# A change to a kernel

A Trainium2 kernel in raw Bass. Each change is traced through the code before it is run; then its result is given, and at the end why.

## The inputs

From the reference program:

~~~python
D_MODEL = 1024
BATCH = 1
SEQ = 256
DEPTH = 2
N_A_LAYERS = DEPTH // 2
N_B_LAYERS = DEPTH - N_A_LAYERS
N_DENSE = (DEPTH + 1) // 2
N_MOE = DEPTH // 2
D_RNN = D_MODEL
N_LRU_BLOCKS = 8
LRU_BW = D_RNN // N_LRU_BLOCKS
CONV_W = 4
LRU_C = 8.0
N_HEADS = 16
HEAD_DIM = 64
D_ATTN = N_HEADS * HEAD_DIM
Q_BLOCK = 128
D_FF = 2816
N_EXPERTS = 8
TOP_K = 2
D_EXP = 3584
EPS = 1e-6
kernel_name = "yoco_rglru_fox_moe_hybrid"
_drawn_inputs = setup_inputs
def setup_inputs(seed: int = 0) -> dict:
    key = jax.random.key(seed)
    ks = jax.random.split(key, 24)
    f32 = jnp.float32
    def nrm(k, shape, fan_in):
        return jax.random.normal(k, shape, f32) * (fan_in ** -0.5)
    x = jax.random.normal(ks[0], (BATCH, SEQ, D_MODEL), f32)
    norm_g = 1.0 + 0.02 * jax.random.normal(ks[1], (DEPTH, 2, D_MODEL), f32)
    lru_w_in = nrm(ks[2], (N_A_LAYERS, D_MODEL, 2 * D_RNN), D_MODEL)
    lru_conv_w = nrm(ks[3], (N_A_LAYERS, CONV_W, D_RNN), CONV_W)
    lru_conv_b = 0.02 * jax.random.normal(ks[4], (N_A_LAYERS, D_RNN), f32)
    lru_gate_w = nrm(ks[5], (N_A_LAYERS, 2, N_LRU_BLOCKS, LRU_BW, LRU_BW), LRU_BW)
    lru_gate_b = 0.1 * jax.random.normal(ks[6], (N_A_LAYERS, 2, D_RNN), f32)
    u = jax.random.uniform(ks[7], (N_A_LAYERS, D_RNN), f32, minval=0.9, maxval=0.999)
    s = u ** (1.0 / LRU_C)
    lru_lambda = jnp.log(s) - jnp.log1p(-s)
    lru_w_out = nrm(ks[8], (N_A_LAYERS, D_RNN, D_MODEL), D_RNN)
    kv_norm_g = 1.0 + 0.02 * jax.random.normal(ks[9], (D_MODEL,), f32)
    w_kvf = nrm(ks[10], (D_MODEL, 2 * D_ATTN + N_HEADS), D_MODEL)
    b_f = 3.0 + 0.5 * jax.random.normal(ks[11], (N_HEADS,), f32)
    fox_w_qg = nrm(ks[12], (N_B_LAYERS, D_MODEL, 2 * D_ATTN), D_MODEL)
    fox_w_o = nrm(ks[13], (N_B_LAYERS, D_ATTN, D_MODEL), D_ATTN)
    mlp_w_gu = nrm(ks[14], (N_DENSE, D_MODEL, 2 * D_FF), D_MODEL)
    mlp_w_down = nrm(ks[15], (N_DENSE, D_FF, D_MODEL), D_FF)
    moe_router = nrm(ks[16], (N_MOE, D_MODEL, N_EXPERTS), D_MODEL)
    moe_w_gu = nrm(ks[17], (N_MOE, N_EXPERTS, D_MODEL, 2 * D_EXP), D_MODEL)
    moe_w_down = nrm(ks[18], (N_MOE, N_EXPERTS, D_EXP, D_MODEL), D_EXP)
    final_norm_g = 1.0 + 0.02 * jax.random.normal(ks[19], (D_MODEL,), f32)
    return {"x": x, "norm_g": norm_g, "lru_w_in": lru_w_in, "lru_conv_w": lru_conv_w,
            "lru_conv_b": lru_conv_b, "lru_gate_w": lru_gate_w, "lru_gate_b": lru_gate_b,
            "lru_lambda": lru_lambda, "lru_w_out": lru_w_out, "kv_norm_g": kv_norm_g,
            "w_kvf": w_kvf, "b_f": b_f, "fox_w_qg": fox_w_qg, "fox_w_o": fox_w_o,
            "mlp_w_gu": mlp_w_gu, "mlp_w_down": mlp_w_down, "moe_router": moe_router,
            "moe_w_gu": moe_w_gu, "moe_w_down": moe_w_down, "final_norm_g": final_norm_g}
def setup_inputs(seed=0):
    import zlib
    import numpy as np
    out = dict(_drawn_inputs(seed))
    spreads = {}
    factors = {'kv_norm_g': 3.728, 'final_norm_g': 2.83}
    for name, (base, spread) in spreads.items():
        noise = np.random.default_rng([zlib.crc32(name.encode()), seed]).standard_normal(out[name].shape)
        drawn = base * np.exp(spread * noise) if base else spread * noise
        out[name] = __import__('jax').numpy.asarray(drawn.astype(out[name].dtype))
    for name, factor in factors.items():
        out[name] = (out[name] * factor).astype(out[name].dtype)
    return out
~~~

## The kernel

This version passes the check below. Parts that the changes do not touch are left out, as marked.

~~~python
from contextlib import ExitStack
import concourse.bass as bass
from concourse import mybir
P = 128
D = 1024
T = 256
NT = T // P
KD = D // P
NHEADS = 16
HD = D // NHEADS
D_FF = 2816
D_EXP = 3584
NE = 8
EPS = 1e-6
# ... lines 15 to 17 left out
UW = 2048
RAW = 6
SPL = 3
LEAD = SPL - 1
HALF = D // 2
PS = 4
NPH = NHEADS // 2
# ... lines 25 to 27 left out
U_K = U_FF + 3 * PAIRS
U_V, U_Q, U_G, U_O = U_K + 4, U_K + 8, U_K + 12, U_K + 16
U_MOE = U_O + 4
JU = 42
J6 = JU // RAW
NPAIR = 4
WIDE = 1024
G_AT, U_AT, D_AT = (0, 8, 20, 32), (4, 12, 24, 34), (16, 28, 36, 40)
GU_UNITS, D_UNITS = (4, 4, 4, 2), (4, 4, 4, 2)
T_AT = (11, 23, 33, 38)
TOK_AFTER = 38
TOK_LOAD_AT = 10
ROWS = 2 * NE * P
# ... lines 41 to 46 stand in the diff
                lru_w_out, kv_norm_g, w_kvf, b_f, fox_w_qg, fox_w_o, mlp_w_gu, mlp_w_down,
                moe_router, moe_w_gu, moe_w_down, final_norm_g, out):
    f32, f32r, bf16, i32 = mybir.dt.float32, mybir.dt.float32r, mybir.dt.bfloat16, mybir.dt.int32
    ALU, ACT, AX = mybir.AluOpType, mybir.ActivationFunctionType, mybir.AxisListType
    ctx = ExitStack()
    with ctx:
        def sb(name, shape, dt=f32, into=ctx):
            return into.enter_context(nc.sbuf_tensor(name, shape, dt))
        def sem(name):
            return ctx.enter_context(nc.semaphore(name))
        raw = sb("raw", [P, RAW, UW])
        w_hi = sb("w_hi", [P, SPL, UW], f32r)
        w_lo = sb("w_lo", [P, SPL, UW], f32r)
        act_hi = sb("act_hi", [P, KD, T], f32r)
        act_lo = sb("act_lo", [P, KD, T], f32r)
        alt_hi = sb("alt_hi", [P, KD, T], f32r)
        alt_lo = sb("alt_lo", [P, KD, T], f32r)
        x = sb("x", [P, NT, D])
        xs = sb("xs", [P, NT, D])
        ident = sb("ident", [P, P])
        ones = sb("ones", [P, T])
        upto = sb("upto", [P, P])
        before = sb("before", [P, P])
        mask2 = sb("mask2", [P, 2 * P])
        iota = sb("iota", [P, P])
        rows = sb("rows", [P, P])
        cols = sb("cols", [P, R_END])
        wf_raw = sb("wf_raw", [P, KD, NHEADS])
# ... lines 75 to 87 stand in the diff
        half_gb = sb("half_gb", [P, 2 * KD])
        negmax = sb("negmax", [P, PS, NT])
        psums = sb("psums", [P, PS, NT])
        pinv = sb("pinv", [P, PS, NT])
# ... lines 92 to 98 stand in the diff
        row_i = sb("row_i", [P, 2, NT], i32)
        prod = sb("prod", [P, 2, NT, NE])
        gate_t = sb("gate_t", [P, 2, NT])
        first_row = sb("first_row", [P, NT, NE])
        zeros = sb("zeros", [P, D])
        njobs_f = sb("njobs_f", [P, 2])
        last_pair = sb("last_pair", [P, 1], i32)
        slot_l = sb("slot_l", [P, NT])
        gate_l = sb("gate_l", [P, NT])
        scrap = sb("scrap", [P, 1])
# ... lines 109 to 117 left out
        with ExitStack() as att:
            k_T = sb("k_T", [P, KD, T], f32, att)
# ... lines 120 to 122 left out
            c_neg = sb("c_neg", [P, T], f32r, att)
            c_sel = sb("c_sel", [P, NPH, P], f32r, att)
# ... lines 125 to 130 stand in the diff
            silu = sb("silu", [P, WIDE], f32, ffn)
# ... lines 132 to 134 left out
            sel = sb("sel", [P, NT, P], f32r, ffn)
            sel_f = sb("sel_f", [P, NT, P], f32, ffn)
            sel_T = sb("sel_T", [P, T], f32r, ffn)
            gfin_bc = sb("gfin_bc", [P, D], f32, ffn)
            gmoe_bc = sb("gmoe_bc", [P, D], f32, ffn)
            xs_g = sb("xs_g", [P, NT, D], f32, ffn)
        banks2 = [ctx.enter_context(nc.psum_tensor(f"bank{2 * i}_{2 * i + 1}", [P, WIDE], f32)) for i in range(4)]
# ... lines 142 to 146 left out
        bank = [banks2[i // 2][:, (i % 2) * 512:(i % 2 + 1) * 512] for i in range(8)]
# ... lines 148 to 150 left out
        hi_done, lo_done, unit_used = sem("hi_done"), sem("lo_done"), sem("unit_used")
# ... lines 152 to 156 left out
        small_hi, small_lo = sem("small_hi"), sem("small_lo")
        lam_abs, lam_exp = sem("lam_abs"), sem("lam_exp")
        sq_act, sq_dve, msq_ready, rstd_ready, xs_ready = (sem(n) for n in ("sq_act", "sq_dve", "msq_ready", "rstd_ready", "xs_ready"))
        norm_T, act_hi_done, act_lo_done = sem("norm_T"), sem("act_hi_done"), sem("act_lo_done")
        link_v = sem("link_v")
        tap_ready, xc_ready, gates_done, half_ready = (sem(n) for n in ("tap_ready", "xc_ready", "gates_done", "half_ready"))
        sig_done, loga_ready, decay_done, bx_done, sqrt_done, gelu_done = (sem(n) for n in ("sig_done", "loga_ready", "decay_done", "bx_done", "sqrt_done", "gelu_done"))
        yl_ready, alt_hi_done, alt_lo_done, x_added = (sem(n) for n in ("yl_ready", "alt_hi_done", "alt_lo_done", "x_added"))
        silu_done, h_done, hid_hi_done, hid_lo_done = (sem(n) for n in ("silu_done", "h_done", "hid_hi_done", "hid_lo_done"))
# ... lines 166 to 173 stand in the diff
        sell_built, sell_T, selT_ready, yhi_done, ylo_done, scattered = (sem(n) for n in ("sell_built", "sell_T", "selT_ready", "yhi_done", "ylo_done", "scattered"))
        y_back = [[sem(f"y_back{t}{c}") for c in range(2)] for t in range(NT)]
        e_silu, e_h, e_T, e_hid_hi, e_hid_lo = (sem(n) for n in ("e_silu", "e_h", "e_T", "e_hid_hi", "e_hid_lo"))
        x_final, out_ready = sem("x_final"), sem("out_ready")
# ... lines 178 to 254 left out
        def _(pool):
# ... lines 256 to 271 left out
            def norm_scale(n):
                pool.wait_ge(sq_act, n + 1)
                pool.wait_ge(sq_dve, n + 1)
                g.tensor_scalar(msq[:, n, :], ss[:, n, :], 1.0 / D, EPS, ALU.mult, ALU.add).then_inc(msq_ready, 1)
                pool.wait_ge(msq_ready, n)
                g.tensor_tensor(rstd[:, n, :], msq[:, n, :], neghalf[:], ALU.pow).then_inc(rstd_ready, 1)
# ... lines 278 to 289 left out
                pool.dma_start(tok_rows[b * P:(b + 1) * P, :], zeros[:]).then_inc(tok_blank, 16)
# ... lines 291 to 302 stand in the diff
            pool.wait_ge(xsg_ready, NT)
# ... lines 304 to 311 left out
            g.tensor_tensor(zeros[:, 0:2], neghalf[:], neghalf[:], ALU.add).then_inc(y_most_stored, 1)
            pool.wait_ge(y_most_stored, 1)
            for t in range(NT):
# ... lines 315 to 321 stand in the diff
            def split_hi(u, n=0):
                act.wait_ge(raw_full[u % RAW], raw_count(u, n))
                if not (isinstance(n, int) and u + RAW * n < SPL):
                    act.wait_ge(unit_used, units(u, n) - SPL + 1)
                a.activation(w_hi[:, u % SPL, :], raw[:, u % RAW, :], ACT.Copy).then_inc(hi_done, 1)
            def squares(n):
                a.activation(xs[:, 0, :], x[:, 0, :], ACT.Square, accum_out=ss[:, n, 0:1]).then_inc(sq_act, 1)
            def norm_hi(m, gain, hi, lo_before=None):
                for c in range(KD):
                    if lo_before is not None:
                        if c % 2 == 0:
                            act.wait_ge(act_lo_done, lo_before + c + 2)
                    elif c % 2 == 0:
                        act.wait_ge(norm_T, 4 * m + c // 2 + 1)
                    a.activation(hi[:, c, :], bank[c // 2][:, (c % 2) * T:(c % 2 + 1) * T], ACT.Copy,
                                 scale=cols[:, gain + c:gain + c + 1]).then_inc(act_hi_done, 1)
# ... lines 338 to 413 left out
            split_hi(10)
            gated_hi(2)
# ... lines 416 to 422 stand in the diff
            act.wait_ge(x_added, 3)
            squares(1)
# ... lines 425 to 506 left out
            out_gate(NPH - 1)
            probs_T(NPH - 1)
# ... lines 509 to 536 stand in the diff
                if p:
                    act.wait_ge(e_h, NPAIR * j + p)
                n = 256 * GU_UNITS[p]
                a.activation(silu[:, 0:n], banks2[0][:, 0:n], ACT.Silu).then_inc(e_silu, 1)
# ... lines 541 to 544 left out
            def expert_pair(i, final):
                a.activation(scrap[:], ident[:, 0:1], ACT.Silu)
                for b in range(2):
# ... lines 548 to 568 left out
                    else:
                        act.wait_ge(y_stored, 16 * j + 1)
                        act.wait_ge(y_blank, 16 * (ROWS // P))
                        a.activation(y_sb[:], banks2[2][:], ACT.Copy).then_inc(y_free, 1)
# ... lines 573 to 586 stand in the diff
            chain = [0]
            def link(ins):
                chain[0] += 1
                ins.then_inc(link_v, 1)
                dve.wait_ge(link_v, chain[0])
            def split_lo(u, n=0):
                dve.wait_ge(hi_done, units(u, n) + 1)
                v.tensor_tensor(w_lo[:, u % SPL, :], raw[:, u % RAW, :], w_hi[:, u % SPL, :].bitcast(f32),
                                ALU.subtract).then_inc(lo_done, 1)
            def squares(n):
                v.tensor_tensor_reduce(out=xs[:, 1, :], in0=x[:, 1, :], in1=x[:, 1, :], scale=1.0, scalar=0.0,
                                       op0=ALU.mult, op1=ALU.add, accum_out=ss[:, n, 1:2]).then_inc(sq_dve, 1)
            def scale_x(n):
                dve.wait_ge(rstd_ready, n + 1)
                for t in range(NT):
                    v.tensor_scalar(xs[:, t, :], x[:, t, :], rstd[:, n, t:t + 1], None, ALU.mult).then_inc(xs_ready, 1)
            def norm_lo(i, gain, hi, lo, chunks=range(KD)):
                for c in chunks:
                    if c % 2 == 0:
                        dve.wait_ge(act_hi_done, KD * i + c + 2)
                    v.scalar_tensor_tensor(out=lo[:, c, :], in0=bank[c // 2][:, (c % 2) * T:(c % 2 + 1) * T],
                                           scalar=cols[:, gain + c:gain + c + 1], in1=hi[:, c, :].bitcast(f32),
                                           op0=ALU.mult, op1=ALU.subtract).then_inc(act_lo_done, 1)
# ... lines 610 to 624 left out
            def add_to_x(count_sem, banks, halves=(0, 1)):
                for t in range(NT):
                    for half in halves:
                        part = x[:, t, HALF * half:HALF * half + HALF]
                        v.tensor_tensor(part, part, banks(t, half), ALU.add).then_inc(count_sem, 1)
# ... lines 630 to 722 left out
            for e in range(NE):
                v.memset(first_row[:, :, e:e + 1], float(P * e))
            link(v.memset(head_1[:], 0.0))
# ... lines 726 to 734 stand in the diff
            add_to_x(x_added, lambda t, half: bank[2 * half + t][:], (0,))
            split_lo(13)
            dve.wait_ge(unit_used, U_OUT + 4)
# ... lines 738 to 809 left out
            def norms(i):
                b = 2 * (i % 2)
                dve.wait_ge(p_exp, 4 * i + 4)
                link(v.reciprocal(pinv[:, b:b + 2, :], psums[:, b:b + 2, :]))
                for e in range(2):
# ... lines 815 to 820 stand in the diff
                v.scalar_tensor_tensor(out=q_T[:, i, :], in0=tg[:, i, :], scalar=1.0, in1=bank[4 + i % 2][:, 0:T],
                                       op0=ALU.add, op1=ALU.mult).then_inc(o_ready, 1)
# ... lines 823 to 837 left out
            gated_heads(NPH - 1)
            split_lo(U_O + 2)
# ... lines 840 to 917 stand in the diff
                u, n = U_MOE + g, 2 * J6 * i
                dve.wait_ge(hi_done, units(u, n) + 1)
                hi, lo = moe_slot(g)
                v.tensor_tensor(lo, raw[:, u % RAW, :], hi.bitcast(f32), ALU.subtract).then_inc(lo_done, 1)
# ... lines 922 to 933 left out
            def expert_pair(i, final):
                for b in range(2):
                    j = 2 * i + b
                    final_job = final and b == 1
                    for k in range(JU):
                        for p in range(NPAIR):
                            if k == U_AT[p] + GU_UNITS[p]:
# ... lines 941 to 946 stand in the diff
                                            act_hi[:, 0:4, :].rearrange("p c n -> p (c n)").bitcast(f32), ALU.subtract).then_inc(tok_lo_done, 1)
                        if not (final_job and k + MLEAD >= JU):
# ... lines 949 to 958 left out
            def expert_gates():
# ... lines 960 to 967 left out
                for c in range(2):
                    last = v.tensor_tensor(gate_t[:, c, :], row_f[:, 1, c, :], rcol[:, 1, :], ALU.mult)
# ... lines 970 to 982 stand in the diff
            expert_pair(pair, True)
# ... lines 984 to 987 left out
            for half in range(2):
                for t in range(NT):
                    w = slice(HALF * half, HALF * half + HALF)
                    dve.wait_ge(scattered, 2 * half + t + 1)
                    last = v.scalar_tensor_tensor(out=x[:, t, w], in0=bank[2 * t + half], scalar=gate_l[:, t:t + 1], in1=x[:, t, w],
                                                  op0=ALU.mult, op1=ALU.add)
# ... lines 994 to 1004 stand in the diff
            t_ = nc.tensor
            def mm3(dst, l_hi, l_lo, r_hi, r_lo, start, stop):
                t_.matmul(dst, l_lo, r_hi, start=start, stop=False)
                t_.matmul(dst, l_hi, r_lo, start=False, stop=False)
                return t_.matmul(dst, l_hi, r_hi, start=False, stop=stop)
            def unit_ready(u, n=0):
                pe.wait_ge(lo_done, units(u, n) + 1)
# ... lines 1012 to 1028 left out
            def moving_unit(u, a_hi, a_lo, k_half, dst, before_k=None):
                unit_ready(u)
                for k in range(4):
                    kk = 4 * k_half + k
                    if before_k:
                        before_k(kk)
                    for t in range(NT):
                        w = slice(k * 512, k * 512 + 512)
# ... lines 1037 to 1042 stand in the diff
            def transpose_x(n):
                for t in range(NT):
                    pe.wait_ge(xs_ready, 2 * n + t + 1)
                    for c in range(KD):
                        dst = bank[c // 2][:, (c % 2) * T + t * P:(c % 2) * T + (t + 1) * P]
                        last = t_.transpose(dst, xs[:, t, c * P:(c + 1) * P], ident[:])
                        if t == NT - 1 and c % 2:
                            last.then_inc(norm_T, 1)
# ... lines 1051 to 1178 left out
            for i in range(NPH):
# ... lines 1180 to 1182 left out
                gate_half(i)
# ... lines 1184 to 1226 stand in the diff
                kt = 2 if GU_UNITS[p] == 4 else 4
                width = 2048 // kt
                for k in range(kt):
                    kk = kt * i + k
# ... lines 1231 to 1260 left out
            def expert_pair(i, final):
                n = 2 * J6 * i
                for b in range(2):
                    j = 2 * i + b
# ... lines 1265 to 1274 stand in the diff
                            hidden_T(j, T_AT.index(k))
                        for p in range(NPAIR):
                            if k == G_AT[p] and p:
# ... lines 1278 to 1285 stand in the diff
                                    pe.wait_ge(y_free, j + 1)
# ... lines 1287 to 1290 left out
                            if D_AT[p] <= k < D_AT[p] + D_UNITS[p]:
# ... lines 1292 to 1306 stand in the diff
                expert_pair(i, False)
            expert_pair(pair, True)
            keep_warm(6, 6)
# ... lines 1310 to 1315 stand in the diff
                    t_.matmul(dst, sel_T[:, t * P:(t + 1) * P], y_hi[:, w], start=False, stop=True).then_inc(scattered, 1)
# ... lines 1317 to 1333 left out
~~~

## The check

Each version is built for the chip and then run in the instruction-level simulator with its race detector on. The run must end, and the outputs must be finite and agree with the reference within bounds. A version can fail by a data race, a semaphore race, a deadlock, NaN or inf, wrong values, a read of memory that it has not written, or a refusal by the build. The simulator fills memory that was never written with NaN and refuses most reads of bytes that still belong to an earlier tile.

## Change 1, to the kernel above

~~~diff
--- before.py
+++ after.py
@@ -41,6 +41,7 @@
 MSPL = 4
 MLEAD = MSPL - 1
 ADD_AT = (14, 17, 21, 25)
+LAST_AT = (4, 8)
 PAD = 8
 R_NORM, R_KVN, R_CB, R_CW, R_GB, R_LAM, R_END = 0, 32, 40, 48, 80, 96, 104
 def yoco_kernel(nc, x_in, norm_g, lru_w_in, lru_conv_w, lru_conv_b, lru_gate_w, lru_gate_b, lru_lambda,
@@ -75,13 +76,12 @@
         wf_hi = sb("wf_hi", [P, KD, NHEADS], f32r)
         wf_lo = sb("wf_lo", [P, KD, NHEADS], f32r)
         rt_raw = sb("rt_raw", [P, KD, NE])
-        rt_hi = sb("rt_hi", [P, KD, NE], f32r)
-        rt_lo = sb("rt_lo", [P, KD, NE], f32r)
+        rt_g = sb("rt_g", [P, KD, NE])
         bf_col = sb("bf_col", [NHEADS, 1])
         head_1 = sb("head_1", [P, NHEADS])
-        ss = sb("ss", [P, 5, NT])
-        msq = sb("msq", [P, 5, NT])
-        rstd = sb("rstd", [P, 5, NT])
+        ss = sb("ss", [P, 4, NT])
+        msq = sb("msq", [P, 4, NT])
+        rstd = sb("rstd", [P, 4, NT])
         neghalf = sb("neghalf", [P, NT])
         lam_s = sb("lam_s", [P, 8, KD])
         m2ls = sb("m2ls", [P, KD])
@@ -92,7 +92,9 @@
         route = sb("route", [P, 12, NT, NE])
         top8 = sb("top8", [P, NT, 8])
         rcol = sb("rcol", [P, 4, NT])
-        logit_T = sb("logit_T", [NE, T])
+        top2 = sb("top2", [P, NT, 8])
+        ms3 = sb("ms3", [P, 2, NT])
+        rstd3 = sb("rstd3", [P, NT])
         slot0 = sb("slot0", [P, NT])
         pick = sb("pick", [P, 2, NT, NE])
         row_f = sb("row_f", [P, 4, 2, NT])
@@ -125,6 +127,7 @@
             prob = sb("prob", [P, PS, 3 * P], f32, att)
             prob_T = sb("prob_T", [P, 2, 3 * P], f32, att)
         tg = th
+        x_T = k_T
         with ExitStack() as ffn:
             hid_hi = sb("hid_hi", [P, 2, 512], f32r, ffn)
             hid_lo = sb("hid_lo", [P, 2, 512], f32r, ffn)
@@ -166,8 +169,9 @@
         f_done, f_abs, f_exp, c_blank, c_ready, c_hi_done, c_lo_done, c_sel_ready = (sem(n) for n in ("f_done", "f_abs", "f_exp", "c_blank", "c_ready", "c_hi_done", "c_lo_done", "c_sel_ready"))
         k_ready, v_ready, q_ready, tg_ready = (sem(n) for n in ("k_ready", "v_ready", "q_ready", "tg_ready"))
         s_done, s_ready, p_exp, p_norm, pt_done, pt_ready, pv_done, o_ready, g_done = (sem(n) for n in ("s_done", "s_ready", "p_exp", "p_norm", "pt_done", "pt_ready", "pv_done", "o_ready", "g_done"))
-        logits_done, logitT_ready, v1_ready, e_ready, mask_ready, rank_done, njobs_ready = (sem(n) for n in ("logits_done", "logitT_ready", "v1_ready", "e_ready", "mask_ready", "rank_done", "njobs_ready"))
-        xs_hi_done, src_ready, moe_blank = sem("xs_hi_done"), sem("src_ready"), sem("moe_blank")
+        logits_done, o_part, v1_ready, e_ready, mask_ready, rank_done, njobs_ready = (sem(n) for n in ("logits_done", "o_part", "v1_ready", "e_ready", "mask_ready", "rank_done", "njobs_ready"))
+        xs_hi_done, src_ready = sem("xs_hi_done"), sem("src_ready")
+        sq3_act, sq3_dve, rstd3_ready, xT_done, xT_copied, xg_ready = (sem(n) for n in ("sq3_act", "sq3_dve", "rstd3_ready", "xT_done", "xT_copied", "xg_ready"))
         sel_built, gathered, tok_hi_done, tok_lo_done = (sem(n) for n in ("sel_built", "gathered", "tok_hi_done", "tok_lo_done"))
         zeros_ready, tok_blank, y_blank, gmoe_loaded, xsg_ready, rows_ready, tok_sent = (sem(n) for n in ("zeros_ready", "tok_blank", "y_blank", "gmoe_loaded", "xsg_ready", "rows_ready", "tok_sent"))
         tok_loaded, tok_T, y_free, y_stored, y_most_stored, moe_added = (sem(n) for n in ("tok_loaded", "tok_T", "y_free", "y_stored", "y_most_stored", "moe_added"))
@@ -291,12 +295,18 @@
             norm_scale(2)
             for b in range(ROWS // P):
                 pool.dma_start(y_rows[b * P:(b + 1) * P, :], zeros[:]).then_inc(y_blank, 16)
-            norm_scale(3)
+            pool.wait_ge(s_done, NPH)
             pool.dma_start(gmoe_bc[:], norm_g[1, 1].partition_broadcast(P)).then_inc(gmoe_loaded, 16)
             pool.dma_start(gfin_bc[:], final_norm_g.partition_broadcast(P)).then_inc(gfin_loaded, 16)
-            pool.wait_ge(xs_hi_done, 1)
-            g.tensor_tensor(alt_lo[:].rearrange("p c n -> p (c n)"), xs[:].rearrange("p t d -> p (t d)"),
-                            alt_hi[:].rearrange("p c n -> p (c n)").bitcast(f32), ALU.subtract).then_inc(src_ready, 1)
+            pool.wait_ge(gmoe_loaded, 16)
+            for half in range(2):
+                w = slice(HALF * half, HALF * half + HALF)
+                for t in range(NT):
+                    pool.wait_ge(x_added, 9 + 2 * half + t)
+                    if half:
+                        pool.wait_ge(sq3_dve, t + 1)
+                        g.tensor_tensor(rstd3[:, t:t + 1], ms3[:, 1, t:t + 1], neghalf[:, 0:1], ALU.pow).then_inc(rstd3_ready, 1)
+                    g.tensor_tensor(xs_g[:, t, w], x[:, t, w], gmoe_bc[:, w], ALU.mult).then_inc(xg_ready, 1)
             g.memset(y_sb[:, 0:1], 0.0).then_inc(y_stored, 1)
             pool.wait_ge(tok_blank, 16 * (ROWS // P))
             pool.wait_ge(rows_ready, 1)
@@ -315,7 +325,7 @@
                 for c, into in enumerate((xs, xs_g)):
                     g.indirect_dma_start(out=into[:, t, :], out_offset=None, in_=y_rows[:, :],
                                          in_offset=bass.IndirectOffsetOnAxis(ap=row_i[:, c, t:t + 1], axis=0)).then_inc(y_back[t][c], 16)
-            norm_scale(4)
+            norm_scale(3)
         @block.scalar
         def _(act):
             a = nc.scalar
@@ -416,7 +426,6 @@
             gated_hi(3)
             act.wait_ge(smallw_loaded, 32)
             a.activation(wf_hi[:], wf_raw[:], ACT.Copy).then_inc(small_hi, 1)
-            a.activation(rt_hi[:], rt_raw[:], ACT.Copy).then_inc(small_hi, 1)
             split_hi(11)
             split_hi(12)
             split_hi(13)
@@ -509,28 +518,43 @@
             heads_hi(NPH - 2)
             split_hi(U_O + 2)
             heads_hi(NPH - 1)
-            for k in range(1, 4):
-                split_hi(U_O + k + LEAD)
-            act.wait_ge(x_added, 11)
-            squares(3)
-            act.wait_ge(xs_ready, 2 * 3 + 2)
-            a.activation(alt_hi[:].rearrange("p c n -> p (c n)"), xs[:].rearrange("p t d -> p (t d)"), ACT.Copy).then_inc(xs_hi_done, 1)
-            norm_hi(3, R_NORM + 3 * KD, act_hi)
+            split_hi(U_O + 1 + LEAD)
+            split_hi(U_O + 2 + LEAD)
+            def square_half(t):
+                act.wait_ge(x_added, 9 + t)
+                a.activation(xs[:, t, 0:HALF], x[:, t, 0:HALF], ACT.Square, scale=1.0 / 32, accum_out=ms3[:, 0, t:t + 1]).then_inc(sq3_act, 1)
+            def copy_xT(t, half):
+                act.wait_ge(xT_done, 2 * half + t + 1)
+                a.activation(x_T[:, 4 * half:4 * half + 4, t * P:(t + 1) * P], bank[6 + t][:].rearrange("p (c n) -> p c n", c=4),
+                             ACT.Copy).then_inc(xT_copied, 1)
+            def source_hi(t):
+                act.wait_ge(rstd3_ready, t + 1)
+                a.activation(alt_hi[:].rearrange("p c n -> p (c n)")[:, t * D:(t + 1) * D], x[:, t, :], ACT.Copy,
+                             scale=rstd3[:, t:t + 1]).then_inc(xs_hi_done, 1)
+            square_half(0)
+            split_hi(U_O + 3 + LEAD)
+            square_half(1)
+            copy_xT(0, 0)
+            copy_xT(1, 0)
+            copy_xT(0, 1)
+            source_hi(0)
+            copy_xT(1, 1)
+            source_hi(1)
             act.wait_ge(v1_ready, 1)
             for t in range(NT):
                 a.activation(route[:, 5, t, :], route[:, 0, t, :], ACT.Exp, bias=rcol[:, 0, t:t + 1]).then_inc(e_ready, 1)
-            def tokens_hi(j):
+            def tokens_hi():
                 for c in range(KD):
-                    if c % 4 == 0:
-                        act.wait_ge(gathered, 2 * j + c // 4 + 1)
-                    a.activation(act_hi[:, c // 2, (c % 2) * P:(c % 2 + 1) * P], bank[6 + c // 4][:, (c % 4) * P:(c % 4 + 1) * P],
+                    if c % 2 == 0:
+                        act.wait_ge(gathered, c // 2 + 1)
+                    a.activation(act_hi[:, c // 2, (c % 2) * P:(c % 2 + 1) * P], bank[4 + c // 2][:, (c % 2) * P:(c % 2 + 1) * P],
                                  ACT.Copy, scale=cols[:, R_NORM + 3 * KD + c:R_NORM + 3 * KD + c + 1]).then_inc(tok_hi_done, 1)
             def moe_hi(i, g):
                 u, n = U_MOE + g, 2 * J6 * i
                 act.wait_ge(raw_full[u % RAW], raw_count(u, n))
                 act.wait_ge(unit_used, units(u, n) - MSPL + 1)
                 if g == MLEAD:
-                    act.wait_ge(gathered, 2)
+                    act.wait_ge(gathered, KD // 2)
                 a.activation(moe_slot(g)[0], raw[:, u % RAW, :], ACT.Copy).then_inc(hi_done, 1)
             def silu_pair(j, p):
                 act.wait_ge(unit_used, U_MOE + JU * j + U_AT[p])
@@ -573,14 +597,17 @@
                         act.wait_ge(y_free, j + 2)
                         act.dma_start(y_rows[bass.ds(P * j, P), :], y_sb[:]).then_inc(y_stored, 16)
             split_hi(U_MOE + 2)
-            tokens_hi(0)
+            tokens_hi()
+            for t in range(NT):
+                act.wait_ge(xg_ready, 3 + t)
+                a.activation(xs_g[:, t, :], xs_g[:, t, :], ACT.Copy, scale=rstd3[:, t:t + 1]).then_inc(xsg_ready, 1)
             act.wait_ge(njobs_ready, 1)
             pair = act.value_load(last_pair[0:1, 0:1], min_val=NE // 2 - 1, max_val=NE - 1)
             with act.Fori(0, pair) as i:
                 expert_pair(i, False)
             expert_pair(pair, True)
             act.wait_ge(x_final, 1)
-            squares(4)
+            squares(3)
         @block.vector
         def _(dve):
             v = nc.vector
@@ -726,9 +753,11 @@
             for row in (0, 32, 64, 96):
                 last = v.tensor_copy(head_1[row:row + NHEADS, :], ident[row:row + NHEADS, row:row + NHEADS])
             link(last)
-            dve.wait_ge(small_hi, 2)
+            dve.wait_ge(small_hi, 1)
             v.tensor_tensor(wf_lo[:], wf_raw[:], wf_hi[:].bitcast(f32), ALU.subtract).then_inc(small_lo, 1)
-            v.tensor_tensor(rt_lo[:], rt_raw[:], rt_hi[:].bitcast(f32), ALU.subtract).then_inc(small_lo, 1)
+            router_gain = cols[:, R_NORM + 3 * KD:R_NORM + 4 * KD].rearrange("p (c o) -> p c o", o=1)
+            v.tensor_tensor(rt_g[:], rt_raw[:], router_gain.to_broadcast([P, KD, NE]), ALU.mult).then_inc(small_lo, 1)
+            v.memset(top2[:], 3e38)
             split_lo(11)
             split_lo(12)
             dve.wait_ge(unit_used, U_OUT + 3)
@@ -815,6 +844,13 @@
                     for t, cut in enumerate((slice(0, P), slice(P, 3 * P))):
                         last = v.tensor_scalar(prob[:, b + e, cut], prob[:, b + e, cut], pinv[:, b + e, t:t + 1], None, ALU.mult)
                 last.then_inc(p_norm, 1)
+            def add_half(t, half):
+                w = slice(HALF * half, HALF * half + HALF)
+                v.tensor_tensor(x[:, t, w], x[:, t, w], bank[2 * half + t][:], ALU.add).then_inc(x_added, 1)
+            def square_rest(t):
+                dve.wait_ge(x_added, 11 + t)
+                v.tensor_tensor_reduce(out=xs[:, t, HALF:], in0=x[:, t, HALF:], in1=x[:, t, HALF:], scale=1.0 / D, scalar=ms3[:, 0, t:t + 1],
+                                       op0=ALU.mult, op1=ALU.add, accum_out=ms3[:, 1, t:t + 1]).then_inc(sq3_dve, 1)
             def gated_heads(i):
                 dve.wait_ge(pv_done, i + 1)
                 dve.wait_ge(tg_ready, i + 1)
@@ -840,78 +876,79 @@
             heads_lo(NPH - 1)
             split_lo(U_O + 1 + LEAD)
             split_lo(U_O + 2 + LEAD)
+            dve.wait_ge(o_part, 1)
+            add_half(0, 0)
             dve.wait_ge(unit_used, U_O + 3)
-            add_to_x(x_added, lambda t, half: bank[2 * half + t][:], (0,))
+            add_half(1, 0)
             split_lo(U_O + 3 + LEAD)
+            dve.wait_ge(o_part, 2)
+            add_half(0, 1)
+            dve.wait_ge(sq3_act, 2)
+            link(v.tensor_scalar(ms3[:, 0, :], ms3[:, 0, :], EPS, None, ALU.add))
+            square_rest(0)
             dve.wait_ge(unit_used, U_O + 4)
-            add_to_x(x_added, lambda t, half: bank[2 * half + t][:], (1,))
-            dve.wait_ge(x_added, 12)
-            squares(3)
-            scale_x(3)
-            norm_lo(4, R_NORM + 3 * KD, act_hi, act_lo)
-            LOG, GT, EQ, MASK, INC, EXP, GATE, OFF, SPILL, SLOT = range(10)
+            add_half(1, 1)
+            square_rest(1)
+            LOG, REST, EQ, MASK, INC, EXP, GATE, OFF, SPILL, SLOT = range(10)
             both = lambda n: route[:, n, :, :]
-            def per_token(col):
-                return col.to_broadcast([P, NT, NE])
-            dve.wait_ge(logits_done, 1)
-            v.tensor_copy(logit_T[:], bank[4][0:NE, 0:T]).then_inc(logitT_ready, 1)
-            dve.wait_ge(logits_done, 2)
-            link(v.tensor_copy(both(LOG), bank[5][:, 0:NT * NE].rearrange("p (t e) -> p t e", t=NT)))
+            def source_lo(t):
+                dve.wait_ge(xs_hi_done, t + 1)
+                flat = lambda a: a[:].rearrange("p c n -> p (c n)")[:, t * D:(t + 1) * D]
+                v.scalar_tensor_tensor(out=flat(alt_lo), in0=x[:, t, :], scalar=rstd3[:, t:t + 1], in1=flat(alt_hi).bitcast(f32),
+                                       op0=ALU.mult, op1=ALU.subtract).then_inc(src_ready, 1)
+            def choose_two(t):
+                dve.wait_ge(logits_done, t + 1)
+                dve.wait_ge(rstd3_ready, t + 1)
+                link(v.tensor_scalar(route[:, LOG, t, :], bank[4 + t][:, 0:NE], rstd3[:, t:t + 1], None, ALU.mult))
+                link(v.max(top8[:, t, :], route[:, LOG, t, :]))
+                link(v.tensor_copy(top2[:, t, 0:2], top8[:, t, 0:2]))
+                link(v.match_replace(route[:, REST, t, :], top2[:, t, :], route[:, LOG, t, :], -3e38))
+                v.tensor_tensor(route[:, MASK, t, :], route[:, LOG, t, :], route[:, REST, t, :], ALU.not_equal).then_inc(mask_ready, 1)
+            rank_ps = banks2[1][:].rearrange("p (t n) -> p t n", t=NT)[:, :, 0:NE]
+            rank = both(EQ)
+            def first_expert(t):
+                dve.wait_ge(rank_done, t + 1)
+                link(v.tensor_tensor(slot0[:, t:t + 1], route[:, OFF, t, 0:1], rank_ps[:, t, 0:1], ALU.add))
+                v.tensor_scalar(sel[:, t, :], iota[:], slot0[:, t:t + 1], None, ALU.is_equal).then_inc(sel_built, 1)
+            source_lo(0)
             for t in range(NT):
-                last = v.max(top8[:, t, :], route[:, LOG, t, :])
-            link(last)
+                choose_two(t)
+                dve.wait_ge(mask_ready, t + 1)
+                link(v.tensor_scalar(route[:, OFF, t, :], route[:, MASK, t, :], 1000.0, -1000.0, ALU.mult, ALU.add))
+            first_expert(0)
+            source_lo(1)
+            first_expert(1)
+            v.tensor_copy(rank, rank_ps)
+            link(v.tensor_reduce(njobs_f[:, 0:1], bank[1][:, 0:NE], AX.X, ALU.max))
             v.tensor_scalar(rcol[:, 0, :], top8[:, :, 0], -1.0, None, ALU.mult).then_inc(v1_ready, 1)
-            v.tensor_tensor(both(GT), both(LOG), per_token(top8[:, :, 1:2]), ALU.is_gt)
-            link(v.tensor_tensor(both(EQ), both(LOG), per_token(top8[:, :, 1:2]), ALU.is_equal))
-            for t in range(NT):
-                v.tensor_tensor_scan(route[:, INC, t, :], ones[:, 0:NE], route[:, EQ, t, :], 0.0, ALU.mult, ALU.add)
-            link(v.tensor_reduce(rcol[:, 1, :], both(GT), AX.X, ALU.add))
-            link(v.tensor_scalar(rcol[:, 2, :], rcol[:, 1, :], -1.0, 2.0, ALU.mult, ALU.add))
-            for t in range(NT):
-                last = v.scalar_tensor_tensor(out=route[:, INC, t, :], in0=route[:, INC, t, :], scalar=rcol[:, 2, t:t + 1],
-                                              in1=route[:, EQ, t, :], op0=ALU.is_le, op1=ALU.mult)
-            link(last)
-            v.tensor_tensor(both(MASK), both(INC), both(GT), ALU.add).then_inc(mask_ready, 1)
-            dve.wait_ge(mask_ready, 1)
-            v.tensor_scalar(both(OFF), both(MASK), 1000.0, -1000.0, ALU.mult, ALU.add)
-            for t in range(NT):
-                last = v.tensor_tensor_scan(prod[:, 0, t, :], ones[:, 0:NE], route[:, MASK, t, :], 0.0, ALU.mult, ALU.add)
-            link(last)
-            for c in range(2):
-                last = v.scalar_tensor_tensor(out=pick[:, c, :, :], in0=prod[:, 0, :, :], scalar=float(c + 1), in1=both(MASK),
-                                              op0=ALU.is_equal, op1=ALU.mult)
-            link(last)
-            dve.wait_ge(rank_done, 1)
-            rank = bank[5][:, 0:NT * NE].rearrange("p (t e) -> p t e", t=NT)
-            link(v.tensor_tensor(slot0[:].rearrange("p (t o) -> p t o", o=1), route[:, OFF, :, 0:1], rank[:, :, 0:1], ALU.add))
-            for t in range(NT):
-                last = v.tensor_scalar(sel[:, t, :], iota[:], slot0[:, t:t + 1], None, ALU.is_equal)
-            last.then_inc(sel_built, 1)
-            v.tensor_scalar(route[:, SPILL, :, :], rank, float(P), float(P * (NE - 1)), ALU.is_ge, ALU.mult)
-            link(v.tensor_tensor(route[:, SLOT, :, :], first_row[:], rank, ALU.add))
-            link(v.tensor_tensor(route[:, SLOT, :, :], route[:, SLOT, :, :], route[:, SPILL, :, :], ALU.add))
-            for c in range(2):
-                last = v.tensor_tensor(prod[:, c, :, :], pick[:, c, :, :], route[:, SLOT, :, :], ALU.mult)
-            link(last)
-            link(v.tensor_reduce(row_f[:, 0, :, :], prod[:], AX.X, ALU.add))
-            v.tensor_copy(row_i[:], row_f[:, 0, :, :]).then_inc(rows_ready, 1)
-            link(v.tensor_reduce(njobs_f[:, 0:1], bank[5][:, NT * NE:NT * NE + NE], AX.X, ALU.max))
             link(v.tensor_scalar(njobs_f[:, 1:2], njobs_f[:, 0:1], float(P), float(NE // 2), ALU.is_gt, ALU.mult))
             v.tensor_scalar(last_pair[:], njobs_f[:, 1:2], float(NE // 2 - 1), None, ALU.add).then_inc(njobs_ready, 1)
-            link(v.tensor_tensor(slot_l[:].rearrange("p (t o) -> p t o", o=1), route[:, OFF, :, NE - 1:NE], rank[:, :, NE - 1:NE], ALU.add))
-            link(v.scalar_tensor_tensor(out=slot_l[:], in0=njobs_f[:, 1:2].to_broadcast([P, NT]), scalar=-float(2 * P // NE), in1=slot_l[:],
-                                        op0=ALU.mult, op1=ALU.add))
-            for t in range(NT):
-                last = v.tensor_scalar(sel_f[:, t, :], iota[:], slot_l[:, t:t + 1], None, ALU.is_equal)
-            last.then_inc(sell_built, 1)
-            v.memset(banks2[2][:], 0.0).then_inc(y_free, 1)
-            split_lo(U_MOE + 2)
-            def tokens_lo(j):
+            def token_rows():
+                for t in range(NT):
+                    last = v.tensor_tensor_scan(prod[:, 0, t, :], ones[:, 0:NE], route[:, MASK, t, :], 0.0, ALU.mult, ALU.add)
+                link(last)
+                for c in range(2):
+                    last = v.scalar_tensor_tensor(out=pick[:, c, :, :], in0=prod[:, 0, :, :], scalar=float(c + 1), in1=both(MASK),
+                                                  op0=ALU.is_equal, op1=ALU.mult)
+                link(last)
+                v.tensor_scalar(route[:, SPILL, :, :], rank, float(P), float(P * (NE - 1)), ALU.is_ge, ALU.mult)
+                link(v.tensor_tensor(route[:, SLOT, :, :], first_row[:], rank, ALU.add))
+                link(v.tensor_tensor(route[:, SLOT, :, :], route[:, SLOT, :, :], route[:, SPILL, :, :], ALU.add))
+                for c in range(2):
+                    last = v.tensor_tensor(prod[:, c, :, :], pick[:, c, :, :], route[:, SLOT, :, :], ALU.mult)
+                link(last)
+                link(v.tensor_reduce(row_f[:, 0, :, :], prod[:], AX.X, ALU.add))
+                v.tensor_copy(row_i[:], row_f[:, 0, :, :]).then_inc(rows_ready, 1)
+                link(v.tensor_tensor(slot_l[:].rearrange("p (t o) -> p t o", o=1), route[:, OFF, :, NE - 1:NE], rank[:, :, NE - 1:NE], ALU.add))
+                link(v.scalar_tensor_tensor(out=slot_l[:], in0=njobs_f[:, 1:2].to_broadcast([P, NT]), scalar=-float(2 * P // NE), in1=slot_l[:],
+                                            op0=ALU.mult, op1=ALU.add))
+                v.memset(pinv[:, 0, 0:1], 0.0).then_inc(y_free, 1)
+            def tokens_lo():
                 for c in range(KD):
-                    if c % 4 == 0:
-                        dve.wait_ge(tok_hi_done, KD * j + c + 4)
+                    if c % 2 == 0:
+                        dve.wait_ge(tok_hi_done, c + 2)
                     part = (slice(None), c // 2, slice((c % 2) * P, (c % 2 + 1) * P))
-                    v.scalar_tensor_tensor(out=act_lo[part], in0=bank[6 + c // 4][:, (c % 4) * P:(c % 4 + 1) * P],
+                    v.scalar_tensor_tensor(out=act_lo[part], in0=bank[4 + c // 2][:, (c % 2) * P:(c % 2 + 1) * P],
                                            scalar=cols[:, R_NORM + 3 * KD + c:R_NORM + 3 * KD + c + 1],
                                            in1=act_hi[part].bitcast(f32), op0=ALU.mult, op1=ALU.subtract).then_inc(tok_lo_done, 1)
             def moe_lo(i, g):
@@ -941,6 +978,15 @@
                                 hid_pair(j, p)
                         if k == T_AT[NPAIR - 1]:
                             hid_lo_pair(j, NPAIR - 1)
+                        if final_job and k == LAST_AT[0]:
+                            for t in range(NT):
+                                last = v.tensor_scalar(sel_f[:, t, :], iota[:], slot_l[:, t:t + 1], None, ALU.is_equal)
+                            last.then_inc(sell_built, 1)
+                        if final_job and k == LAST_AT[1]:
+                            expert_gates()
+                        if final_job and k == TOK_AFTER + 1:
+                            dve.wait_ge(sell_T, 1)
+                            v.tensor_copy(sel_T[:], bank[0][:, 0:T]).then_inc(selT_ready, 1)
                         if k == TOK_AFTER + 1 and not final_job:
                             dve.wait_ge(tok_hi_done, KD + j + 1)
                             v.tensor_tensor(act_lo[:, 0:4, :].rearrange("p c n -> p (c n)"), banks2[0][:],
@@ -970,13 +1016,9 @@
                 link(last)
                 link(v.tensor_tensor(gate_l[:].rearrange("p (t o) -> p t o", o=1), route[:, GATE, :, NE - 1:NE],
                                      rcol[:, 1, :].rearrange("p (t o) -> p t o", o=1), ALU.mult))
-            tokens_lo(0)
-            dve.wait_ge(sell_T, 1)
-            v.tensor_copy(sel_T[:], bank[3][:, 0:T]).then_inc(selT_ready, 1)
-            dve.wait_ge(gmoe_loaded, 16)
-            for t in range(NT):
-                v.tensor_tensor(xs_g[:, t, :], xs[:, t, :], gmoe_bc[:], ALU.mult).then_inc(xsg_ready, 1)
-            expert_gates()
+            tokens_lo()
+            split_lo(U_MOE + 2)
+            token_rows()
             pair = dve.value_load(last_pair[0:1, 0:1], min_val=NE // 2 - 1, max_val=NE - 1)
             with dve.Fori(0, pair) as i:
                 expert_pair(i, False)
@@ -994,11 +1036,11 @@
                     if half:
                         last.then_inc(x_final, 1)
             dve.wait_ge(x_final, 2)
-            squares(4)
-            dve.wait_ge(rstd_ready, 5)
+            squares(3)
+            dve.wait_ge(rstd_ready, 4)
             dve.wait_ge(gfin_loaded, 16)
             for t in range(NT):
-                v.scalar_tensor_tensor(out=xs[:, t, :], in0=x[:, t, :], scalar=rstd[:, 4, t:t + 1], in1=gfin_bc[:],
+                v.scalar_tensor_tensor(out=xs[:, t, :], in0=x[:, t, :], scalar=rstd[:, 3, t:t + 1], in1=gfin_bc[:],
                                        op0=ALU.mult, op1=ALU.mult).then_inc(out_ready, 1)
         @block.tensor
         def _(pe):
@@ -1037,6 +1079,19 @@
                         last = mm3(dst[t][:], a_hi[:, kk, t * P:(t + 1) * P], a_lo[:, kk, t * P:(t + 1) * P],
                                    w_hi[:, u % SPL, w], w_lo[:, u % SPL, w], kk == 0, kk == KD - 1)
                 last.then_inc(unit_used, 1)
+            def moving_unit_by_t(u, a_hi, a_lo, k_half, dst, half_done, before_k=None, between=None):
+                unit_ready(u)
+                for t in range(NT):
+                    if t and between:
+                        between()
+                    for k in range(4):
+                        kk = 4 * k_half + k
+                        if before_k and t == 0:
+                            before_k(kk)
+                        w = slice(k * 512, k * 512 + 512)
+                        last = mm3(dst[t][:], a_hi[:, kk, t * P:(t + 1) * P], a_lo[:, kk, t * P:(t + 1) * P],
+                                   w_hi[:, u % SPL, w], w_lo[:, u % SPL, w], kk == 0, kk == KD - 1)
+                    last.then_inc(unit_used if t else half_done, 1)
             def keep_warm(n, b=7):
                 for _ in range(n):
                     t_.matmul(bank[b][:, 0:T], ones[:, 0:P], ones[:], start=True, stop=True)
@@ -1184,43 +1239,66 @@
                 if i:
                     values(i - 1)
             transpose_probs(NPH - 1)
-            for c in range(4):
-                moving_unit(U_O + c, alt_hi, alt_lo, c // 2, [bank[2 * (c % 2)], bank[2 * (c % 2) + 1]],
-                            (lambda kk: pe.wait_ge(alt_lo_done, 4 + kk + 1)) if c % 2 == 0 else None)
-                if c == 0:
-                    values(NPH - 1)
-            keep_warm(7)
-            pe.wait_ge(x_added, 12)
-            transpose_x(3)
-            keep_warm(4)
-            for k in range(KD):
-                pe.wait_ge(act_lo_done, 4 * KD + k + 1)
-                last = mm3(bank[4][0:NE, 0:T], rt_hi[:, k, :], rt_lo[:, k, :], act_hi[:, k, :], act_lo[:, k, :], k == 0, k == KD - 1)
-            last.then_inc(logits_done, 1)
-            keep_warm(1)
-            pe.wait_ge(logitT_ready, 1)
-            for t in range(NT):
-                last = t_.transpose(bank[5][:, t * NE:(t + 1) * NE], logit_T[:, t * P:(t + 1) * P], ident[0:NE, 0:NE])
-            last.then_inc(logits_done, 1)
-            keep_warm(4)
+            heads_ready = lambda kk: pe.wait_ge(alt_lo_done, 4 + kk + 1)
+            moving_unit(U_O, alt_hi, alt_lo, 0, bank[0:2], heads_ready)
+            values(NPH - 1)
+            moving_unit(U_O + 1, alt_hi, alt_lo, 0, bank[2:4])
+            def transpose_half(t, half):
+                pe.wait_ge(x_added, 9 + 2 * half + t)
+                if half:
+                    pe.wait_ge(xT_copied, t + 1)
+                else:
+                    pe.wait_ge(tg_ready, NPH - 1 + t)
+                for c in range(4):
+                    lo = HALF * half + P * c
+                    last = t_.transpose(bank[6 + t][:, c * P:(c + 1) * P], x[:, t, lo:lo + P], ident[:])
+                last.then_inc(xT_done, 1)
+            def router_half(t, half):
+                pe.wait_ge(xT_copied, 2 * half + t + 1)
+                for c in range(4 * half, 4 * half + 4):
+                    last = t_.matmul(bank[4 + t][:, 0:NE], x_T[:, c, t * P:(t + 1) * P], rt_g[:, c, :], start=c == 0, stop=c == KD - 1)
+                if half:
+                    last.then_inc(logits_done, 1)
+            def first_halves():
+                transpose_half(0, 0)
+                transpose_half(1, 0)
+            moving_unit_by_t(U_O + 2, alt_hi, alt_lo, 1, bank[0:2], o_part, heads_ready)
+            moving_unit_by_t(U_O + 3, alt_hi, alt_lo, 1, bank[2:4], o_part, None, first_halves)
+            pe.wait_ge(o_ready, NPH)
+            transpose_half(0, 1)
+            router_half(0, 0)
+            transpose_half(1, 1)
+            router_half(1, 0)
+            router_half(0, 1)
+            router_half(1, 1)
+            keep_warm(2, 0)
+            m0, m1 = route[:, 3, 0, :], route[:, 3, 1, :]
             pe.wait_ge(mask_ready, 1)
-            m0, m1 = route[:, 3, 0, :], route[:, 3, 1, :]
-            t_.matmul(bank[5][:, 0:NE], before[:], m0, start=True, stop=True)
-            t_.matmul(bank[5][:, NE:2 * NE], ones[:, 0:P], m0, start=True, stop=False)
-            t_.matmul(bank[5][:, NE:2 * NE], before[:], m1, start=False, stop=True)
-            t_.matmul(bank[5][:, 2 * NE:3 * NE], ones[:, 0:P], m0, start=True, stop=False)
-            t_.matmul(bank[5][:, 2 * NE:3 * NE], ones[:, 0:P], m1, start=False, stop=True).then_inc(rank_done, 1)
+            t_.matmul(bank[2][:, 0:NE], before[:], m0, start=True, stop=True).then_inc(rank_done, 1)
+            t_.matmul(bank[3][:, 0:NE], ones[:, 0:P], m0, start=True, stop=False)
+            t_.matmul(bank[1][:, 0:NE], ones[:, 0:P], m0, start=True, stop=False)
+            keep_warm(1, 0)
+            pe.wait_ge(mask_ready, 2)
+            t_.matmul(bank[3][:, 0:NE], before[:], m1, start=False, stop=True)
+            t_.matmul(bank[1][:, 0:NE], ones[:, 0:P], m1, start=False, stop=True).then_inc(rank_done, 1)
             src_hi = alt_hi[:].rearrange("p c n -> p (c n)")
             src_lo = alt_lo[:].rearrange("p c n -> p (c n)")
             def gather():
-                for c in range(KD):
-                    dst = bank[6 + c // 4][:, (c % 4) * P:(c % 4 + 1) * P]
-                    for t in range(NT):
-                        w = slice(t * D + c * P, t * D + (c + 1) * P)
-                        t_.matmul(dst, src_lo[:, w], sel[:, t, :], start=(t == 0), stop=False)
-                        last = t_.matmul(dst, src_hi[:, w], sel[:, t, :], start=False, stop=(t == NT - 1))
-                    if c % 4 == 3:
-                        last.then_inc(gathered, 1)
+                def source(c, t):
+                    dst = bank[4 + c // 2][:, (c % 2) * P:(c % 2 + 1) * P]
+                    w = slice(t * D + c * P, t * D + (c + 1) * P)
+                    t_.matmul(dst, src_lo[:, w], sel[:, t, :], start=t == 0, stop=False)
+                    return t_.matmul(dst, src_hi[:, w], sel[:, t, :], start=False, stop=t == NT - 1)
+                pe.wait_ge(src_ready, 1)
+                pe.wait_ge(sel_built, 1)
+                for c in range(0, KD, 2):
+                    source(c, 0)
+                pe.wait_ge(src_ready, 2)
+                pe.wait_ge(sel_built, 2)
+                for c in range(0, KD, 2):
+                    source(c, 1)
+                    source(c + 1, 0)
+                    source(c + 1, 1).then_inc(gathered, 1)
             def expert_in(u, n, i, p, dst):
                 unit_ready(u, n)
                 hi, lo = moe_slot(u - U_MOE)
@@ -1265,10 +1343,8 @@
                     final_job = final and b == 1
                     for k in range(JU):
                         u = U_MOE + JU * b + k
-                        if k == 0:
-                            pe.wait_ge(tok_lo_done, j + 4)
-                        if k == 2:
-                            pe.wait_ge(tok_lo_done, j + KD)
+                        if k < 4:
+                            pe.wait_ge(tok_lo_done, j + 2 * k + 2)
                         if k == JU - 1 and not final_job:
                             pe.wait_ge(tok_lo_done, j + KD + 1)
                         if k in T_AT:
@@ -1278,8 +1354,6 @@
                                 pe.wait_ge(e_silu, NPAIR * j + p)
                             if k == U_AT[p] and p:
                                 pe.wait_ge(e_h, NPAIR * j + p)
-                            if k == U_AT[p] and p == 0:
-                                pe.wait_ge(selT_ready, 1)
                             if k == D_AT[p]:
                                 pe.wait_ge(e_hid_lo, NPAIR * j + p + 1)
                                 if p == 0:
@@ -1292,15 +1366,13 @@
                                 expert_out(u, n, k - D_AT[p], p)
                         if k == TOK_AFTER and not final_job:
                             tokens_T(j)
-            pe.wait_ge(src_ready, 1)
-            keep_warm(5)
-            pe.wait_ge(sel_built, 1)
+                        if k == TOK_AFTER and final_job:
+                            pe.wait_ge(sell_built, 1)
+                            pe.wait_ge(e_silu, NPAIR * j + NPAIR)
+                            for t in range(NT):
+                                last = t_.transpose(bank[0][:, t * P:(t + 1) * P], sel_f[:, t, :], ident[:])
+                            last.then_inc(sell_T, 1)
             gather()
-            pe.wait_ge(sell_built, 1)
-            for t in range(NT):
-                last = t_.transpose(bank[3][:, t * P:(t + 1) * P], sel_f[:, t, :], ident[:])
-            last.then_inc(sell_T, 1)
-            keep_warm(5, 2)
             pe.wait_ge(njobs_ready, 1)
             pair = pe.value_load(last_pair[0:1, 0:1], min_val=NE // 2 - 1, max_val=NE - 1)
             with pe.Fori(0, pair) as i:
@@ -1310,6 +1382,7 @@
             for half in range(2):
                 w = slice(HALF * half, HALF * half + HALF)
                 pe.wait_ge(ylo_done, half + 1)
+                pe.wait_ge(selT_ready, 1)
                 for t in range(NT):
                     dst = bank[2 * t + half]
                     t_.matmul(dst, sel_T[:, t * P:(t + 1) * P], y_lo[:, w], start=True, stop=False)
~~~

### Trace

1. Hunks in order.
- Constants: `LAST_AT = (4, 8)`.
- SBUF: `rt_hi/rt_lo` become `rt_g`; `ss/msq/rstd` go from 5 to 4 rows; `top2`, `ms3`, `rstd3` are new; `logit_T` goes; `x_T = k_T`.
- Semaphores: `o_part`, `sq3_act`, `sq3_dve`, `rstd3_ready`, `xT_done`, `xT_copied`, `xg_ready` are new.
- Pool: the gain loads wait for `s_done`, a four-trip `xs_g` loop, the final norm is number 3.
- ScalarE: half squares, `copy_xT`, `source_hi`, `tokens_hi` over banks 4-7, `xs_g` scaling.
- VectorE: `rt_g`, `add_half`, `square_rest`, new routing, `token_rows`, last-expert work inside the final job.
- TensorE: `moving_unit_by_t`, transposes of raw `x`, router in banks 4-5, ranks in banks 1-3, gather in banks 4-7, `sel_f` transposed at k=38.

2. `x_added`. Eight increments precede. `add_half` runs (0,0), (1,0), (0,1), (1,1), giving 9, 10, 11, 12. Readers wait for `9 + 2 * half + t`, or for `9 + t` and `11 + t` in the squares: 9, 10, 11, 12. The counts match.

3. Is each output bank complete at its add? `moving_unit_by_t(U_O + 2, ...)` finishes bank 0 with `o_part` 1 and bank 1 with `unit_used` U_O+3. U_O+3 finishes bank 2 with `o_part` 2 and bank 3 with U_O+4. VectorE waits in that order. Units 0 and 1 took k half 0 into banks 0-1 and 2-3, so `kk == 0` and `kk == KD - 1` still open and close each group.

4. Does `first_halves` deadlock? It stands inside U_O+3 and needs `x_added` 10. That needs `unit_used` U_O+3, already signalled by U_O+2. VectorE's preceding `split_lo(U_O + 2 + LEAD)` needs ScalarE's split of U_O+4, which waits for U_O+2 used units. ScalarE's U_O+5 split needs U_O+3. No cycle arises.

5. Banks 6 and 7. `transpose_half(0, 0)` waits for `tg_ready` 7 and `(1, 0)` for 8, covering the last two gate readers if they alternate; the gate destination lines are left out. The second halves wait for `xT_copied` 1 and 2, and ScalarE copies in the order (0,0), (1,0), (0,1), (1,1). `router_half` waits for 1, 2, 3, 4 in its own order 1, 2, 3, 4. Banks 4-5 are protected by `o_ready` NPH, since VectorE reads the head outputs there.

6. Does `x_T` destroy a live tensor? It reuses `k_T`, 8192 bytes per partition at the start of `att`. The ffn block starts with `hid_hi` and `hid_lo`, 4096 each, so exactly those overlay it, and after the attention they are written only by expert jobs that follow `tok_lo_done`. Score reads of `k_T` precede the transposes on TensorE, whose matmuls complete in program order by the Trainium skill's TensorE page.

7. The norm. ScalarE squares with scale 1/32, so its accumulator holds a sum over 1024. VectorE waits for `sq3_act` 2, adds EPS under `link`, then reduces the rest with scale 1/D seeded by `ms3[:, 0, t]`. Pool waits for `sq3_dve` t+1 and raises to -1/2. The units agree, and every `ms3` column has a writer before its reader. Old `xs` readers are over by `x_added` 9.

8. Can `source_hi(0)` overwrite heads still read by U_O+3? It writes flat columns 0-1023, chunks 0-3, while U_O+3 reads chunks 4-7. It also follows `copy_xT(0, 1)`, whose transposes are issued after U_O+3 finishes. `source_hi(1)` follows `copy_xT(1, 1)`. VectorE writes `alt_lo` after `xs_hi_done`. Closed twice.

9. Routing. Logits are raw x times gain-scaled router, scaled by `rstd3` at read. `top2` slots 2-7 hold 3e38 from the early memset, so `match_replace` hits only two values, and `not_equal` gives the mask. Index 3 is MASK, as `m0, m1` need; index 5 is EXP. Bank 2 gets before·m0, bank 3 ones·m0 + before·m1, bank 1 the totals. All three were drained by `x_added` 10-12, and `rank_done` 1 and 2 guard the VectorE reads. Bank 0, used by `keep_warm`, was drained at 9. `expert_gates` is partly left out, so a use there of the dropped `GT` or `per_token` is not visible; the printed lines use neither.

10. Gather. Each bank holds chunks c and c+1. The Trainium skill's PSUM page says a first matmul clears the written bits of its whole bank for the quadrants it writes. `source(c + 1, 0)` starts only after `source(c, 1)` stopped, so the clear cannot harm a partial sum. `gathered` reaches 4 = `KD // 2`. `tok_lo_done` waits at k=0..3 are j+2, j+4, j+6, j+8, matching two chunks per unit; job j has 8+j available. The rank reads precede `tokens_lo`, so expert writes to banks 0-3 are ordered.

11. Was the zeroing of `banks2[2]` needed? It becomes a memset of `pinv` that increments `y_free` once. TensorE writes banks 4-5 only from k=16, after all token reads. Repeated jobs cannot depend on one zeroing, though the start flags of `expert_out` are left out.

12. Final job. VectorE builds `sel_f` at k=4 from `slot_l`; TensorE at k=38 waits for `sell_built` and `e_silu` 4j+4, so ScalarE has left bank 0. VectorE copies `sel_T` at k=39. The scatter waits for `selT_ready`. Unit 38's low part is produced several trips earlier, so k=39 does not block it.

13. `xs_g`. Pool writes give `xg_ready` 1-4 in the order (0,0), (1,0), (0,1), (1,1). ScalarE waits for 3 and 4 and scales in place, then `xsg_ready` releases Pool. Any old prob bytes underneath are dead by `x_added` 9, because output projection followed attention.

14. The gain loads now start at `s_done` NPH. Could `gfin_bc` or `gmoe_bc` overlay something attention still reads, such as values, probabilities or gates? If the three left-out ffn tensors are 4096 bytes each, the two gains occupy roughly bytes 27648-35840 of the overlaid region. With three 8192-byte tensors after `k_T`, that range falls on the third of them, `c_neg` and part of `c_sel`. The last two look like score operands. The third tensor is in left-out lines, as is the increment of `s_done`, so the overlap is unproved either way.

15. Weighing: every printed count, bank and order closes. The riskiest new access is the gain load in step 14, whose ordering line is `pool.wait_ge(s_done, NPH)`; if a value or gate tensor lies beneath it, a data race would come first. The printed lines do not show that, and the forecast is a pass with that reservation.

Verdict before the run: it passes the check (chance of passing: 64 in 100).

### Result

The version passed the check. It also gave the right result on a Trainium2 chip.

## Why change 1 passed

A near version failed with a data race:

~~~text
RaceCondition: Single-core race (core 0)
WRITE(scrap) without proper synchronization with prior op WRITE(scrap) which is Activation instruction #264, but this WRITE is only synchronized with Activation instructions through #261.
Prior Instruction I-1548 : ACT Activation out=[dt.float32@scrap_set:[[1, 128], [1, 1]]] in=[dt.float32@ident_set:[[128, 128], [1, 1]], 0, 1, 0] func=ActivationFunctionType.Silu 
Current Instruction I-3394 : DVE Memset wait:S[link_v]>=78 out=[dt.float32@scrap_set:[[1, 128], [1, 1]]] mode=Const constant=0  update:S[y_free]++1
~~~

From that version to this one:

~~~diff
--- before.py
+++ after.py
@@ -943,5 +943,5 @@
                 link(v.scalar_tensor_tensor(out=slot_l[:], in0=njobs_f[:, 1:2].to_broadcast([P, NT]), scalar=-float(2 * P // NE), in1=slot_l[:],
                                             op0=ALU.mult, op1=ALU.add))
-                v.memset(scrap[:], 0.0).then_inc(y_free, 1)
+                v.memset(pinv[:, 0, 0:1], 0.0).then_inc(y_free, 1)
             def tokens_lo():
                 for c in range(KD):
~~~

The fragile place is the small instruction that gives `y_free` its first count, which job 0 needs at `pe.wait_ge(y_free, j + 1)`. The change replaces `v.memset(banks2[2][:], 0.0)` with a write whose value is unused, so its target must belong to no other engine at that time.

The line that keeps it right is `v.memset(pinv[:, 0, 0:1], 0.0).then_inc(y_free, 1)`. In the printed lines `pinv` is written by `v.reciprocal` and read by `v.tensor_scalar`, both on VectorE, whose queue is strict FIFO by the Trainium skill's PSUM page. The attention work on it is long past, with many `link` waits between.

The near version wrote `scrap[:]` instead. ScalarE writes `scrap` too: `a.activation(scrap[:], ident[:, 0:1], ACT.Silu)` opens `expert_pair`. The message names Activation I-1548 against VectorE Memset I-3394, synchronized only through Activation #261, not #264. The operands it prints for I-1548, a Silu from one column of `ident` into `scrap`, are those of that line, the only printed instruction that writes `scrap` on ScalarE. ScalarE can enter `expert_pair` after `njobs_ready`, which VectorE signals before `token_rows()`, so nothing orders the two writes.

The rule, two engines writing the same bytes need an ordering wait, comes from the message and the language of the check. In the kernel before the change, no printed VectorE line wrote `scrap`.

The trace in hindsight. The pass rests on the counts of steps 2 to 13, which recount correctly: `x_added` 9 to 12, `gathered` 4, and `tok_lo_done` j+2 to j+8.

Step 11 met the decisive line ("It becomes a memset of pinv that increments `y_free` once") but did not ask which engine owns `pinv`, so the near fault's risk was left unexamined.

Step 15 ranked the gain load of step 14 as riskiest instead. That doubt, with the `s_done` increment and the overlaid tensors in left-out lines, is settled for this run by the pass. So are the unseen parts of `expert_gates` (step 9), the `tg_ready` readers (step 5) and the `expert_out` start flags (step 11).

To carry over. When an instruction is kept only for its semaphore increment and its target is moved, check which engines write or read the new target around it; a throwaway buffer such as `scrap` may already be another engine's throwaway buffer.
